# A change to a kernel

A Trainium2 kernel in raw Bass. Each change is traced through the code before it is run; then its result is given, and at the end why.

## The inputs

From the reference program:

~~~python
D_MODEL = 1024
BATCH = 1
SEQ = 256
DEPTH = 2
HEAD_DIM = 64
BLOCK = 128
ROPE_THETA = 10000.0
EPS = 1e-6
NEG = -1e30
N_BRANCH = 3
BRANCH_WIDTH = D_MODEL // 4
SB_HEADS = BRANCH_WIDTH // HEAD_DIM
MLA_HEADS = 4
MLA_V = BRANCH_WIDTH // MLA_HEADS
MLA_NOPE = 64
MLA_ROPE = 32
MLA_Q_LORA = D_MODEL // 4
MLA_KV_LORA = D_MODEL // 8
DIL_CONFIGS = ((128, 1), (512, 4), (2048, 16))
DIL_HEADS = BRANCH_WIDTH // HEAD_DIM
SB_COLS = 3 * SB_HEADS * HEAD_DIM
MLA_COLS = MLA_Q_LORA + MLA_KV_LORA + MLA_ROPE
DIL_COLS = len(DIL_CONFIGS) * 3 * DIL_HEADS * HEAD_DIM
GATE_COLS = N_BRANCH * D_MODEL
IN_COLS = SB_COLS + MLA_COLS + DIL_COLS + GATE_COLS
N_GROUPS = 4
EXPERTS_PER_GROUP = 4
N_EXPERTS = N_GROUPS * EXPERTS_PER_GROUP
TOP_K = 2
D_EXPERT = D_MODEL // 4
kernel_name = "hybrid_sb_mla_dilated_hmoe"
_drawn_inputs = setup_inputs
def setup_inputs(seed: int = 0) -> dict:
    key = jax.random.key(seed)
    ks = jax.random.split(key, 24)
    f32 = jnp.float32
    def nrm(k, shape, fan_in):
        return jax.random.normal(k, shape, f32) * (fan_in ** -0.5)
    def gain(k, shape):
        return 1.0 + 0.02 * jax.random.normal(k, shape, f32)
    x = jax.random.normal(ks[0], (BATCH, SEQ, D_MODEL), f32)
    offset = jax.random.randint(ks[1], (BATCH, 1), 0, 4096, dtype=jnp.int32)
    positions = offset + jnp.arange(SEQ, dtype=jnp.int32)[None, :]
    return {
        "x": x,
        "positions": positions,
        "g_mix": gain(ks[2], (DEPTH, D_MODEL)),
        "w_in": nrm(ks[3], (DEPTH, D_MODEL, IN_COLS), D_MODEL),
        "g_q_lat": gain(ks[4], (DEPTH, MLA_Q_LORA)),
        "w_uq": nrm(ks[5], (DEPTH, MLA_Q_LORA, MLA_HEADS * (MLA_NOPE + MLA_ROPE)), MLA_Q_LORA),
        "g_kv_lat": gain(ks[6], (DEPTH, MLA_KV_LORA)),
        "w_ukv": nrm(ks[7], (DEPTH, MLA_KV_LORA, MLA_HEADS * (MLA_NOPE + MLA_V)), MLA_KV_LORA),
        "w_branch": nrm(ks[8], (DEPTH, N_BRANCH, BRANCH_WIDTH, D_MODEL), BRANCH_WIDTH),
        "w_out": nrm(ks[9], (DEPTH, D_MODEL, D_MODEL), D_MODEL),
        "g_ffn": gain(ks[10], (DEPTH, D_MODEL)),
        "w_group_router": nrm(ks[11], (DEPTH, D_MODEL, N_GROUPS), D_MODEL),
        "b_group_router": 0.01 * jax.random.normal(ks[12], (DEPTH, N_GROUPS), f32),
        "w_expert_router": nrm(ks[13], (DEPTH, D_MODEL, N_EXPERTS), D_MODEL),
        "b_expert_router": 0.01 * jax.random.normal(ks[14], (DEPTH, N_EXPERTS), f32),
        "w_gate": nrm(ks[15], (DEPTH, N_EXPERTS, D_MODEL, D_EXPERT), D_MODEL),
        "w_up": nrm(ks[16], (DEPTH, N_EXPERTS, D_MODEL, D_EXPERT), D_MODEL),
        "w_down": nrm(ks[17], (DEPTH, N_EXPERTS, D_EXPERT, D_MODEL), D_EXPERT),
        "g_final": gain(ks[18], (D_MODEL,)),
    }
def setup_inputs(seed=0):
    import zlib
    import numpy as np
    out = dict(_drawn_inputs(seed))
    spreads = {}
    factors = {'g_q_lat': 8.0,
     'g_kv_lat': 6.711,
     'b_group_router': 3.814,
     'b_expert_router': 4.615,
     'g_final': 2.904}
    for name, (base, spread) in spreads.items():
        noise = np.random.default_rng([zlib.crc32(name.encode()), seed]).standard_normal(out[name].shape)
        drawn = base * np.exp(spread * noise) if base else spread * noise
        out[name] = __import__('jax').numpy.asarray(drawn.astype(out[name].dtype))
    for name, factor in factors.items():
        out[name] = (out[name] * factor).astype(out[name].dtype)
    return out
~~~

## The kernel

This version passes the check below. Parts that the changes do not touch are left out, as marked.

~~~python
import numpy as np
D_MODEL = 1024
SEQ = 256
DEPTH = 2
HEAD = 64
THETA = 10000.0
EPS = 1e-6
NEG = -1e30
P = 128
TILES = SEQ // P
CHUNKS = D_MODEL // P
BRANCHES = 3
WIDTH = D_MODEL // 4
HEADS = WIDTH // HEAD
NOPE, ROPE = 64, 32
MLA_QK = NOPE + ROPE
GROUPS, PER_GROUP = 4, 4
EXPERTS = GROUPS * PER_GROUP
DIL = ((128, 1), (512, 4), (2048, 16))
UNIT = CHUNKS * WIDTH
RAW_SLOTS = 4
SPLIT_SLOTS = 3
MIX = ["sbq", "sbk", "cq", "ckv", "sbv", "kr", "d0q", "d0k", "d0v", "uq", "d1q", "ukv",
       "d1k", "d1v", "d2q", "d2k", "d2v"]
# ... lines 25 to 27 left out
MIX_UNITS = len(MIX)
MOE = ["A0", "B0", "A1", "B1", "D0", "A2", "B2", "D1", "A3", "B3", "D2", "D3"]
MOE_SPLIT = [name for name in MOE if name[0] != "D"]
GROUP_UNITS = len(MOE_SPLIT)
MOE_UNITS = GROUPS * GROUP_UNITS
MOE_SLOTS = SPLIT_SLOTS + 1
DOWN_SLOTS = PER_GROUP
assert MIX_UNITS % RAW_SLOTS == MIX_UNITS % SPLIT_SLOTS == 0
assert GROUP_UNITS % RAW_SLOTS == GROUP_UNITS % MOE_SLOTS == 0
PJ = [(f"norm{c}", "dve") for c in range(4)]
# ... lines 38 to 49 left out
PJ_TOTAL = {who: sum(w == who for _, w in PJ) for who in ("act", "dve")}
LAST_FILL = [{"uq": "uq1", "ukv": "ukvv"}.get(name, f"{name}_3" if name[:6] == "branch" else name)
             for name in MIX[:-4]]
ROTATIONS = ["sw_kr", "sw_d0q", "sw_d0k", "sw_mq0", "sw_mq1", "sw_d1q", "sw_d1k", "sw_d2q", "sw_d2k"]
JOBS = [("mla", h, None) for h in range(HEADS)] + [("dil", h, b) for h in range(HEADS) for b in range(2)]
CONST = {}
# ... lines 56 to 60 left out
    CONST[_name] = (_at, _at + _n)
    _at += _n
CONST_COLS = _at
FRONT_COLS = CONST["before"][0]
# ... lines 65 to 71 stand in the diff
    from concourse import mybir
# ... lines 73 to 76 left out
    def place(name, shape, dtype=F32, at=None):
        size = 4 * int(np.prod(shape[1:]))
        if at is None:
            at = cursor[0]
            cursor[0] += (size + 31) // 32 * 32
        return nc.alloc_sbuf_tensor_at(name, shape, dtype, offset=at), at
    raw, _ = place("raw", [P, RAW_SLOTS, UNIT])
    w_hi, _ = place("w_hi", [P, SPLIT_SLOTS, UNIT], F32R)
    w_lo, _ = place("w_lo", [P, SPLIT_SLOTS, UNIT], F32R)
    xt, _ = place("xt", [P, TILES, D_MODEL])
# ... lines 87 to 91 left out
    hTf, hTf_at = place("hTf", [P, CHUNKS, SEQ])
    lat, _ = place("lat", [P, 3, SEQ], F32, hTf_at)
    lat_sq, _ = place("lat_sq", [P, 3, SEQ], F32, hTf_at + 3072)
    lat_diag, _ = place("lat_diag", [P, 4, P], F32, hTf_at + 6144)
    xgf, _ = place("xgf", [P, CHUNKS, P], F32, hTf_at)
    merged, _ = place("merged", [P, CHUNKS, SEQ], F32, hTf_at)
    hT_hi, hh_at = place("hT_hi", [P, CHUNKS, SEQ], F32R)
    hT_lo, hl_at = place("hT_lo", [P, CHUNKS, SEQ], F32R)
    m_hi, _ = place("m_hi", [P, CHUNKS, SEQ], F32R, hh_at)
    m_lo, _ = place("m_lo", [P, CHUNKS, SEQ], F32R, hl_at)
    xg_hi, _ = place("xg_hi", [P, CHUNKS, P], F32R, hh_at)
    xg_lo, _ = place("xg_lo", [P, CHUNKS, P], F32R, hh_at + 4096)
    y_hi, _ = place("y_hi", [P, D_MODEL], F32R, hl_at)
    y_lo, _ = place("y_lo", [P, D_MODEL], F32R, hl_at + 4096)
    cst, _ = place("cst", [P, CONST_COLS])
    all_params, _ = place("all_params", [P, DEPTH, PARAM_COLS])
    par, _ = place("par", [P, PARAM_COLS])
# ... lines 109 to 114 stand in the diff
    region = cursor[0]
    gates, gates_at = place("gates", [P, BRANCHES, CHUNKS, SEQ])
    sb_a, _ = place("sb_a", [P, 1536], F32, gates_at)
    sb_b, _ = place("sb_b", [P, 1536], F32, gates_at + 6144)
    sb_c, _ = place("sb_c", [P, 1536], F32, gates_at + 12288)
    lat_hi, _ = place("lat_hi", [P, 3, SEQ], F32R, gates_at + 18432)
    lat_lo, _ = place("lat_lo", [P, 3, SEQ], F32R, gates_at + 21504)
    dil_at = cursor[0]
    dq, dk, dv = ([place(f"d{g}{c}", [P, 2, SEQ])[0] for g in range(3)] for c in "qkv")
    mq, _ = place("mq", [P, HEADS, SEQ])
    mk, _ = place("mk", [P, HEADS, SEQ])
    mv, _ = place("mv", [P, TILES, WIDTH])
# ... lines 127 to 129 left out
    sbk, _ = place("sbk", [P, 2, SEQ])
    sbv, _ = place("sbv", [P, TILES, WIDTH])
# ... lines 132 to 138 stand in the diff
    full_turns, _ = place("full_turns", [P, 4, SEQ], F32, dil_at + 6144)
    end_mix = cursor[0]
    w_down, _ = place("w_down", [P, DOWN_SLOTS, UNIT], F32, dil_at)
    cursor[0] = region
    extra_hi, _ = place("extra_hi", [P, UNIT], F32R)
    extra_lo, _ = place("extra_lo", [P, UNIT], F32R)
    scomb, _ = place("scomb", [P, PER_GROUP])
    next_scomb, _ = place("next_scomb", [P, PER_GROUP])
    gcomb, _ = place("gcomb", [P, TILES, PER_GROUP])
    sel, _ = place("sel", [P, TILES, P])
    selT, _ = place("selT", [P, TILES, P], F32R)
    comb, _ = place("comb", [P, TILES, EXPERTS])
    slot_of, _ = place("slot_of", [P, TILES * GROUPS])
    logits, _ = place("logits", [P, TILES, GROUPS + EXPERTS])
    el, _ = place("el", [P, TILES, EXPERTS])
    r1, _ = place("r1", [P, TILES, EXPERTS])
    r2, _ = place("r2", [P, TILES, EXPERTS])
    hot1, _ = place("hot1", [P, TILES, EXPERTS])
    hot2, _ = place("hot2", [P, TILES, EXPERTS])
    ghot, _ = place("ghot", [P, TILES, GROUPS])
    g1, _ = place("g1", [P, TILES, GROUPS])
    th, _ = place("th", [P, 2, WIDTH])
# ... lines 161 to 171 stand in the diff
    ctx = ExitStack()
    with ctx:
        ps = ctx.enter_context(nc.psum_tensor("ps", [P, 8, 512], F32))
        def sem(name):
            return ctx.enter_context(nc.semaphore(name))
        OV = ps[:, 3, :]
        SC = ps[:, 4:6, :].rearrange("p b n -> p (b n)")
        TR = ps[:, 6:8, :].rearrange("p b n -> p (b n)")
        GU = [ps[:, 0, :], ps[:, 1, :]]
        HT = [ps[:, 2, 0:256], ps[:, 3, 0:256]]
        SELT, SCOMB = ps[:, 2, 256:512], ps[:, 3, 256:256 + PER_GROUP]
        TR2 = ps[:, 6:8, 0:256]
        def alone(eng, sem_, value):
            eng.wait_ge(sem_, value)
            eng.sem_inc(waits_carried, 1)
# ... lines 187 to 190 left out
        weights_landed = [sem(f"weights_landed{s}") for s in range(RAW_SLOTS)]
        x_landed, const_landed, params_landed = sem("x_landed"), sem("const_landed"), sem("params_landed")
        front_landed = sem("front_landed")
        down_landed = [sem(f"down_landed{s}") for s in range(DOWN_SLOTS)]
        pos_landed, gfin_landed, out_stored = sem("pos_landed"), sem("gfin_landed"), sem("out_stored")
        split_hi, split_lo = sem("split_hi"), sem("split_lo")
        out_used, a_used, d_used = sem("out_used"), sem("a_used"), sem("d_used")
        pj_full, pj_act, pj_dve = sem("pj_full"), sem("pj_act"), sem("pj_dve")
# ... lines 199 to 201 left out
        angles_ready, tables_ready = sem("angles_ready"), sem("tables_ready")
# ... lines 203 to 208 left out
        lat_sq_ready, lat_full, lat_var, lat_rstd = (sem("lat_sq_ready"), sem("lat_full"),
# ... lines 210 to 216 stand in the diff
        av_done = sem("av_done")
# ... lines 218 to 221 left out
        route_max, route_exp, ghot_ready, routed = (sem("route_max"), sem("route_exp"),
                                                    sem("ghot_ready"), sem("routed"))
        gcomb_ready, scomb_full, scomb_ready = sem("gcomb_ready"), sem("scomb_full"), sem("scomb_ready")
        next_scomb_ready = sem("next_scomb_ready")
        sel_ready, gather_full, selT_ready, xgf_ready = (sem("sel_ready"), sem("gather_full"),
# ... lines 227 to 233 stand in the diff
        block = ctx.enter_context(nc.Block())
        def slot_width(n):
            return FILL.get(MIX[n], UNIT) if n < MIX_UNITS else UNIT
        def pj_emptied(name):
            i = PJ_INDEX[name]
            who = PJ[i][1]
            return who, sum(w == who for _, w in PJ[:i + 1])
        def moe_slot(v):
            slot = v % MOE_SLOTS
            return (extra_hi[:, :], extra_lo[:, :]) if slot == SPLIT_SLOTS else (w_hi[:, slot, :], w_lo[:, slot, :])
# ... lines 244 to 298 left out
        def _(act):
            def split(u, width=UNIT, hi=None):
                slot = u % RAW_SLOTS
                hi = w_hi[:, u % SPLIT_SLOTS, :] if hi is None else hi
                act.wait_ge(weights_landed[slot], 16 * (landed + u // RAW_SLOTS + 1))
                act.activation(hi[:, 0:width], raw[:, slot, 0:width], ACT.Copy).then_inc(split_hi, 1)
# ... lines 305 to 318 left out
            with act.Fori(0, DEPTH) as layer:
# ... lines 320 to 324 left out
                def after(u):
                    if u < MIX_UNITS - 4:
                        full(LAST_FILL[u])
                    elif u < MIX_UNITS - 1:
                        act.wait_ge(out_used, layer * 3 + u - (MIX_UNITS - 4) + 1)
                    else:
                        act.wait_ge(mix_full, layer + 1)
                    split(u + SPLIT_SLOTS, slot_width(u + SPLIT_SLOTS))
# ... lines 333 to 362 left out
                after(4)
# ... lines 364 to 369 stand in the diff
                after(6)
# ... lines 371 to 415 left out
                for i in range(12):
# ... lines 417 to 420 left out
                    act.activation(gates[:, i // 4, 2 * (i % 4):2 * (i % 4) + 2, :], pj(f"gate{i}"), ACT.Tanh,
                                   scale=0.5).then_inc(pj_act, 1)
                    if i < 11:
                        exps(i + 1)
# ... lines 425 to 433 stand in the diff
                                   scale=0.5).then_inc(m_hi_ready, 1)
# ... lines 435 to 441 left out
                def gathered_high(q):
                    for i in range(2):
# ... lines 444 to 487 stand in the diff
                    one_pass(act.snap(before + 1))
                act.wait_ge(x_moe, end * GROUPS + 1)
                squares()
        @block.gpsimd
        def _(pool):
# ... lines 493 to 518 left out
            parts = [6.25, 0.033203125]
# ... lines 520 to 523 left out
            step(pool.tensor_scalar(tables[:, 2:4, :], tables[:, 2:4, :], 0.25 * two_pi, None, ALU.add))
# ... lines 525 to 537 stand in the diff
            steps = {"layer": 0}
# ... lines 539 to 547 left out
            def split(n, u, width=UNIT, slots=None):
                dve.wait_ge(split_hi, n + 1)
                hi, lo = slots or (w_hi[:, u % SPLIT_SLOTS, :], w_lo[:, u % SPLIT_SLOTS, :])
                dve.tensor_tensor(lo[:, 0:width], raw[:, u % RAW_SLOTS, 0:width],
                                  hi[:, 0:width].bitcast(F32), ALU.subtract).then_inc(split_lo, 1)
# ... lines 553 to 561 left out
            with dve.Fori(0, DEPTH) as layer:
# ... lines 563 to 567 left out
                def chain(ins):
                    link(ins, base)
                def full(name):
                    dve.wait_ge(pj_full, layer * len(PJ) + PJ_INDEX[name] + 1)
                def after(u):
                    split(first + u + SPLIT_SLOTS, u + SPLIT_SLOTS, slot_width(u + SPLIT_SLOTS))
                def scaled_transposes(prefix, gain, c):
                    full(f"{prefix}{c}")
                    g = param(gain)[:, 2 * c:2 * c + 2].unsqueeze(2).broadcast_to([P, 2, SEQ])
# ... lines 577 to 593 stand in the diff
                    dve.wait_ge(hT_hi_ready, layer * 4 + c + 1)
                    dve.tensor_tensor(hT_lo[:, 2 * c:2 * c + 2, :], hTf[:, 2 * c:2 * c + 2, :],
                                      hT_hi[:, 2 * c:2 * c + 2, :].bitcast(F32), ALU.subtract).then_inc(hT_ready, 1)
# ... lines 597 to 635 left out
                dve.tensor_scalar(stat[:, 58:60], OV[:, 2:4], 1.0 / P, EPS, ALU.mult,
                                  ALU.add).then_inc(lat_var, 1)
                after(6)
                dve.wait_ge(lat_rstd, layer + 1)
# ... lines 640 to 649 stand in the diff
# ... lines 650 to 657 left out
                for z, lo, hi, _ in blocks:
                    ins = dve.tensor_tensor(two(sb_b[:, lo:hi]), z, two(sb_b[:, lo:hi]), ALU.add)
# ... lines 660 to 671 stand in the diff
                    dve.tensor_tensor(o_lo[n][:, :, :], OV.rearrange("p (c t) -> p c t", c=2),
                                      o_hi[n][:, :, :].bitcast(F32), ALU.subtract).then_inc(o_ready, 1)
                rows = slice(0, MLA_QK)
# ... lines 675 to 692 stand in the diff
# ... lines 693 to 697 left out
                    rows = ((0, 128), (128, 384)) if kind == "mla" else ((0, w),)
# ... lines 699 to 732 left out
                for i in range(12):
# ... lines 734 to 740 left out
                    if i == 5:
                        for j in range(4):
                            merge(0, j)
# ... lines 744 to 751 stand in the diff
# ... lines 752 to 769 left out
                group_logits = logits[:, :, 0:GROUPS]
                def over(col, n):
                    return stat[:, col:col + 2].unsqueeze(2).broadcast_to([P, TILES, n])
                def first_largest(hot, values, top, tmp, n):
                    chain(dve.tensor_reduce(stat[:, top:top + 2], values, AX.X, ALU.max))
                    chain(dve.tensor_tensor(tmp, values, over(top, n), ALU.is_equal))
                    order = const(f"first{n}").unsqueeze(1).broadcast_to([P, TILES, n])
# ... lines 777 to 783 stand in the diff
                wide = lambda a: a.unsqueeze(3).broadcast_to([P, TILES, GROUPS, PER_GROUP])
# ... lines 785 to 811 left out
                def count_passes():
                    chain(dve.tensor_scalar(stat[:, 45:46], stat[:, 44:45], float(P), 1.0, ALU.is_gt, ALU.add))
                    chain(dve.tensor_tensor(rounds_f[:, :], rounds_f[:, :], stat[0:1, 45:46], ALU.add))
                    dve.tensor_copy(rounds[:, :], rounds_f[:, :]).then_inc(routed, 1)
# ... lines 816 to 822 stand in the diff
                    dve.tensor_copy(gcomb[:, :, :],
                                    comb[:, :, bass.ds(g * PER_GROUP, PER_GROUP)]).then_inc(gcomb_ready, 1)
                def gathered(q, i):
                    dve.wait_ge(gather_full, 2 * q + i + 1)
                    gain = param("g_ffn")[:, 4 * i:4 * i + 4].unsqueeze(2).broadcast_to([P, 4, P])
                    dve.tensor_tensor(xgf[:, 4 * i:4 * i + 4, :],
                                      TR[:, 512 * i:512 * (i + 1)].rearrange("p (c s) -> p c s", s=P), gain,
                                      ALU.mult).then_inc(xgf_ready, 1)
                def low_gathered(q, i):
                    dve.wait_ge(xg_hi_ready, 2 * q + i + 1)
# ... lines 833 to 841 stand in the diff
                            dve.wait_ge(scomb_ready, q + 1)
                        dve.wait_ge(th_ready, q * PER_GROUP + e + 1)
                        dve.scalar_tensor_tensor(out=hid[:, e % 2, :], in0=th[:, e % 2, :], scalar=1.0,
                                                 in1=GU[e % 2][:, 0:WIDTH], op0=ALU.add,
                                                 op1=ALU.mult).then_inc(dve_gchain, 1)
                        dve.wait_ge(dve_gchain, q * PER_GROUP + e + 1)
# ... lines 848 to 863 stand in the diff
                        if e == 2 and not last:
# ... lines 865 to 869 left out
                    if not last:
                        low_gathered(q + 1, 0)
                        low_gathered(q + 1, 1)
                        dve.wait_ge(hid_ready, q * PER_GROUP + PER_GROUP)
                        dve.wait_ge(next_scomb_ready, next_scombs + 1)
# ... lines 875 to 904 stand in the diff
                    one_pass(dve.snap(before + 1))
            dve.wait_ge(rstd_ready, 2 * DEPTH + 1)
# ... lines 907 to 912 left out
        def _(pe):
            def product(out_, lhs, rhs, start, stop, **kw):
                pe.matmul(out_, lhs[1], rhs[0], start=start, stop=False, **kw)
                pe.matmul(out_, lhs[0], rhs[1], start=False, stop=False, **kw)
                return pe.matmul(out_, lhs[0], rhs[0], start=False, stop=stop, **kw)
# ... lines 918 to 926 left out
            with pe.Fori(0, DEPTH) as layer:
# ... lines 928 to 958 left out
                def features(name, wait=None):
                    project(MIX.index(name), [(name, [(0, P, 0), (P, P, SEQ)])], WIDTH, wait=wait)
# ... lines 961 to 1005 left out
# ... lines 1006 to 1015 stand in the diff
                    pe.matmul(SC[:, i * 512:(i + 1) * 512], const("later"), near[:, i * 512:(i + 1) * 512],
# ... lines 1017 to 1145 left out
                for k in range(CHUNKS):
                    if k % 2 == 0:
                        pe.wait_ge(pj_dve, layer * PJ_TOTAL["dve"] + pj_emptied(f"moe_norm{k // 2}")[1])
                    for t, acc in enumerate((b, OV)):
                        ins = pe.matmul(acc[:, 0:GROUPS + EXPERTS], hTf[:, k, t * P:(t + 1) * P], router[:, k, :],
                                        start=k == 0, stop=k == CHUNKS - 1)
# ... lines 1152 to 1162 stand in the diff
                    if isinstance(g, int):
                        pe.wait_ge(hn_ready, layer * 2 + 2)
# ... lines 1165 to 1171 stand in the diff
# ... lines 1172 to 1190 left out
                def group(r, g, last):
                    q = pe.snap(r * GROUPS + g)
                    def transposed_hidden(e):
# ... lines 1194 to 1196 left out
                        for f in range(2):
                            ins = pe.transpose(HT[e % 2][:, f * P:(f + 1) * P], hid[:, e % 2, f * P:(f + 1) * P],
# ... lines 1199 to 1214 stand in the diff
                            gate_up(q, "A", e)
# ... lines 1216 to 1227 left out
                    for t, acc in enumerate((TR, SC)):
                        for n in range(2):
                            half_ = slice(n * 512, (n + 1) * 512)
# ... lines 1231 to 1244 stand in the diff
                    one_pass(pe.snap(before + 1))
# ... lines 1246 to 1270 left out
    for dim, rows, lo in ((HEAD, P, 0), (ROPE, MLA_QK, NOPE)):
# ... lines 1272 to 1306 left out
    for layer in range(DEPTH):
# ... lines 1308 to 1366 left out
~~~

## The check

Each version is built for the chip and then run in the instruction-level simulator with its race detector on. The run must end, and the outputs must be finite and agree with the reference within bounds. A version can fail by a data race, a semaphore race, a deadlock, NaN or inf, wrong values, a read of memory that it has not written, or a refusal by the build. The simulator fills memory that was never written with NaN and refuses most reads of bytes that still belong to an earlier tile. The race detector takes semaphore waits and drains, with what follows from them, as order. Queue order serves between TensorE's matmuls and transposes, except in the row-tile case below; on another engine it does not order a compute instruction's write after an earlier compute instruction's read, whatever the distance. It also counts as data races, when nothing orders them, two engines on one PSUM bank and 32-partition quadrant, reads included; two matmuls from different row tiles of one tiling mode into one bank and quadrant; and two Pool instructions in which different Q7 cores both read or both write the same 16 partitions, the cores being counted from each operand's start partition. A wait on an engine's compute instruction covers its earlier compute instructions. Most reads of SBUF or PSUM bytes last written under another tensor's name are refused, padding included.

## Change 1, to the kernel above

~~~diff
--- before.py
+++ after.py
@@ -65,7 +65,7 @@
 PARAM = {"g_mix": (0, 8), "g_ffn": (8, 16), "g_q": (16, 18), "g_kv": (18, 19), "router": (19, 179),
          "bias": (179, 199)}
 PARAM_COLS = 199
-DVE_LAYER_STEPS = 65
+DVE_LAYER_STEPS = 55
 ACT_LAYER_STEPS = 2
 def build(nc, x, positions, mix_weights, moe_weights, params, g_final, constants, out):
     import concourse.bass as bass
@@ -109,6 +109,7 @@
     gfin, _ = place("gfin", [P, D_MODEL])
     tables, _ = place("tables", [P, 4, SEQ])
     rope = {k: tables[:, i, :] for i, k in enumerate(("sin64", "sin96", "cos64", "cos96"))}
+    exact_cst, _ = place("exact_cst", [P, 3, P], F32R)
     stat, _ = place("stat", [P, 64])
     rounds_f, _ = place("rounds_f", [1, 1])
     rounds, _ = place("rounds", [1, 1], I32)
@@ -132,7 +133,8 @@
     probs, _ = place("probs", [P, 2, 768], F32, sbq_at)
     pT, pT_at = place("pT", [P, 6, P])
     kr, _ = place("kr", [P, SEQ], F32, pT_at)
-    rope_tmp, _ = place("rope_tmp", [P, 2, SEQ], F32, pT_at + 1024)
+    rope_tmp = [place("rope_tmp0", [P, 2, SEQ], F32, pT_at + 1024)[0],
+                place("rope_tmp1", [P, 2, SEQ], F32, hTf_at + 3072)[0]]
     pos_i, _ = place("pos_i", [P, SEQ], I32, dil_at)
     pos_f, _ = place("pos_f", [P, SEQ], F32, dil_at + 1024)
     turns, _ = place("turns", [P, 4, SEQ], F32, dil_at + 2048)
@@ -161,11 +163,17 @@
     assert cursor[0] <= dil_at, (cursor[0], dil_at)
     cursor[0] = dil_at + 4 * DOWN_SLOTS * UNIT
     hid, _ = place("hid", [P, 2, WIDTH])
-    hidT, _ = place("hidT", [P, 2, 2, P])
+    hidT, _ = place("hidT", [P, 2, P])
+    hidT_hi, _ = place("hidT_hi", [P, 2, P], F32R)
+    hidT_lo, _ = place("hidT_lo", [P, 2, P], F32R)
+    down_hi = [place("down_hi0", [P, D_MODEL], F32R)[0], place("down_hi1", [P, D_MODEL], F32R, hTf_at + 4096)[0]]
+    down_lo, _ = place("down_lo", [P, DOWN_SLOTS, UNIT], F32R, dil_at)
     assert max(end_mix, cursor[0]) <= nc.sbuf_usable_end, (end_mix, cursor[0], nc.sbuf_usable_end)
     def const(name, rows=P):
         a, b = CONST[name]
         return cst[0:rows, a:b]
+    def exact(name):
+        return exact_cst[:, ("ident", "before", "ones").index(name), :]
     def param(name):
         a, b = PARAM[name]
         return par[:, a:b]
@@ -210,7 +218,8 @@
                                                      sem("lat_var"), sem("lat_rstd"))
         diag_ready, lat_spread = sem("diag_ready"), sem("lat_spread")
         lat_normed, lat_hi_ready, lat_ready = sem("lat_normed"), sem("lat_hi_ready"), sem("lat_ready")
-        roped = sem("roped")
+        kr_roped = sem("kr_roped")
+        roped, rope_chain = sem("roped"), sem("rope_chain")
         sc_full, max_ready, exp_ready, probs_ready = (sem("sc_full"), sem("max_ready"),
                                                       sem("exp_ready"), sem("probs_ready"))
         tr_full, pT_ready = sem("tr_full"), sem("pT_ready")
@@ -227,7 +236,8 @@
                                                          sem("selT_ready"), sem("xgf_ready"))
         xg_hi_ready, xg_ready = sem("xg_hi_ready"), sem("xg_ready")
         gu_full, th_ready, hid_ready, ht_full = sem("gu_full"), sem("th_ready"), sem("hid_ready"), sem("ht_full")
-        hidT_ready = sem("hidT_ready")
+        hidT_hi_ready, hidT_lo_ready, hidT_ready = sem("hidT_hi_ready"), sem("hidT_lo_ready"), sem("hidT_ready")
+        down_hi_ready, down_ready = sem("down_hi_ready"), sem("down_ready")
         y_full, y_hi_ready, y_ready, scatter_full, x_moe = (sem("y_full"), sem("y_hi_ready"), sem("y_ready"),
                                                             sem("scatter_full"), sem("x_moe"))
         out_ready, waits_carried = sem("out_ready"), sem("waits_carried")
@@ -364,6 +374,10 @@
                 copy("sbv", sbv[:, :, :])
                 after(5)
                 with act.If(1 - layer):
+                    act.wait_ge(front_landed, 16)
+                    act.wait_ge(const_landed, 16)
+                    for name in ("ident", "before", "ones"):
+                        act.activation(exact(name), const(name), ACT.Copy)
                     act.wait_ge(angles_ready, 1)
                     act.activation(tables[:, :, :], tables[:, :, :], ACT.Sin).then_inc(tables_ready, 1)
                 copy("kr", kr[0:MLA_QK, :], pj("kr")[0:MLA_QK, 0:SEQ])
@@ -425,9 +439,9 @@
                     out_of_transposes(i)
                     if i == 5:
                         after(MIX.index("branch0"))
-                after(MIX.index("branch1"))
                 act.wait_ge(ov_full, layer * BRANCHES + 3)
                 act.activation(o_hi[2][:, :, :], OV, ACT.Copy).then_inc(o_hi_ready, 1)
+                after(MIX.index("branch1"))
                 for j in range(4):
                     act.wait_ge(merged_done, layer * 4 + j + 1)
                     act.activation(m_hi[:, 2 * j:2 * j + 2, :], merged[:, 2 * j:2 * j + 2, :], ACT.Copy,
@@ -444,44 +458,59 @@
                         act.wait_ge(xgf_ready, 2 * q + i + 1)
                         act.activation(xg_hi[:, 4 * i:4 * i + 4, :], xgf[:, 4 * i:4 * i + 4, :],
                                        ACT.Copy).then_inc(xg_hi_ready, 1)
+                def ahead(q, v):
+                    n = v + SPLIT_SLOTS
+                    landed = act.snap((layer + 1) * (MIX_UNITS // RAW_SLOTS) + q * (GROUP_UNITS // RAW_SLOTS))
+                    act.wait_ge(weights_landed[n % RAW_SLOTS], 16 * (landed + n // RAW_SLOTS + 1))
+                    act.activation(moe_slot(n)[0], raw[:, n % RAW_SLOTS, :], ACT.Copy).then_inc(split_hi, 1)
                 def group(r, g, last):
                     q = act.snap(r * GROUPS + g)
-                    landed = act.snap((layer + 1) * (MIX_UNITS // RAW_SLOTS) + q * (GROUP_UNITS // RAW_SLOTS))
-                    def ahead(v):
-                        n = v + SPLIT_SLOTS
-                        act.wait_ge(weights_landed[n % RAW_SLOTS], 16 * (landed + n // RAW_SLOTS + 1))
-                        act.activation(moe_slot(n)[0], raw[:, n % RAW_SLOTS, :], ACT.Copy).then_inc(split_hi, 1)
                     def tanh(e):
                         act.wait_ge(gu_full, q * PER_GROUP + e + 1)
                         act.activation(th[:, e % 2, :], GU[e % 2][:, 0:WIDTH], ACT.Tanh,
                                        scale=0.5).then_inc(th_ready, 1)
                     def transposed_hidden(e):
                         act.wait_ge(ht_full, q * PER_GROUP + e + 1)
-                        act.activation(hidT[:, e % 2, :, :], HT[e % 2], ACT.Copy).then_inc(hidT_ready, 1)
-                    ahead(0)
+                        if e % 2 == 0:
+                            act.activation(hidT_hi[:, :, :], HT[0], ACT.Copy).then_inc(hidT_hi_ready, 1)
+                        else:
+                            act.activation(hidT[:, :, :], HT[1], ACT.Copy).then_inc(hidT_ready, 1)
+                    def high_down(e):
+                        act.wait_ge(down_landed[e], 16 * (q + 1))
+                        for f in range(2):
+                            ins = act.activation(down_hi[f][:, :], w_down[:, e, f * D_MODEL:(f + 1) * D_MODEL], ACT.Copy)
+                        ins.then_inc(down_hi_ready, 1)
+                    high_down(0)
                     for e in range(PER_GROUP):
                         act.wait_ge(a_used, q * PER_GROUP + e + 1)
                         if e >= 1:
                             transposed_hidden(e - 1)
-                        ahead(2 * e + 1)
+                        if e >= 1:
+                            ahead(q, 2 * e + 1)
                         tanh(e)
                         if e == 0:
                             act.activation(selT[:, :, :], SELT, ACT.Copy).then_inc(selT_ready, 1)
+                            ahead(q, 1)
                         if e < PER_GROUP - 1:
-                            ahead(2 * e + 2)
+                            ahead(q, 2 * e + 2)
+                        if e == 2:
+                            high_down(2)
                     if not last:
                         gathered_high(q + 1)
                     transposed_hidden(PER_GROUP - 1)
+                    if not last:
+                        ahead(q, GROUP_UNITS)
                     act.wait_ge(y_full, q + 1)
                     act.activation(y_hi[:, :], SC[:, :], ACT.Copy).then_inc(y_hi_ready, 1)
-                def one_pass(r):
+                def one_pass(r, first_of_layer=False):
                     gathered_high(r * GROUPS)
-                    if r is before:
+                    if first_of_layer:
                         route_exponentials()
+                    ahead(act.snap(r * GROUPS), 0)
                     with act.Fori(0, GROUPS - 1) as g:
                         group(r, g, False)
                     group(r, GROUPS - 1, True)
-                one_pass(before)
+                one_pass(before, True)
                 alone(act, routed, layer + 2)
                 end = act.value_load(rounds[0:1, 0:1], min_val=0, max_val=2 * DEPTH)
                 with act.If(end - before - 1):
@@ -525,13 +554,53 @@
             pool.tensor_scalar(tables[:, :, :], tables[:, :, :], 3.1415925, -3.1415925, ALU.min,
                                ALU.max).then_inc(angles_ready, 1)
             with pool.Fori(0, DEPTH) as layer:
+                alone(pool, routed, layer + 1)
+                before = pool.value_load(rounds[0:1, 0:1], min_val=0, max_val=2 * DEPTH)
+                def rotate(name, dst, use, rows, cos):
+                    i = ROTATIONS.index(name)
+                    if i == 1:
+                        alone(pool, roped, layer * len(ROTATIONS) + 1)
+                    alone(pool, pj_act, layer * PJ_TOTAL["act"] + pj_emptied(use)[1])
+                    alone(pool, tables_ready, 1)
+                    h = dst.shape[1]
+                    table = rope[cos][rows, :].unsqueeze(1).broadcast_to([dst.shape[0], h, SEQ])
+                    alone(pool, pj_dve, layer * PJ_TOTAL["dve"] + pj_emptied(name)[1])
+                    pool.tensor_tensor(dst, dst, table, ALU.mult).then_inc(rope_chain, 1)
+                    alone(pool, rope_chain, layer * len(ROTATIONS) + i + 1)
+                    return pool.tensor_tensor(dst, dst, rope_tmp[i % 2][rows, 0:h, :], ALU.add)
                 pool.wait_ge(lat_var, layer + 1)
                 rsqrt(stat[:, 60:64], stat[:, 56:60], const("minus_half")).then_inc(lat_rstd, 1)
+                rows = slice(0, MLA_QK)
+                rotate("sw_kr", kr[rows, :].unsqueeze(1), "kr", rows, "cos96").then_inc(kr_roped, 1)
+                alone(pool, kr_roped, layer + 1)
+                pool.tensor_copy(mk[NOPE:MLA_QK, :, :],
+                                 kr[NOPE:MLA_QK, :].unsqueeze(1).broadcast_to([ROPE, HEADS, SEQ])).then_inc(roped, 1)
+                for name, dst in (("d0q", dq[0]), ("d0k", dk[0])):
+                    rotate(f"sw_{name}", dst[:, :, :], name, slice(0, P), "cos64").then_inc(roped, 1)
+                for i in range(2):
+                    rotate(f"sw_mq{i}", mq[rows, 2 * i:2 * i + 2, :], f"uq{i}", rows, "cos96").then_inc(roped, 1)
+                for name, dst in (("d1q", dq[1]), ("d1k", dk[1]), ("d2q", dq[2]), ("d2k", dk[2])):
+                    rotate(f"sw_{name}", dst[:, :, :], name, slice(0, P), "cos64").then_inc(roped, 1)
                 for j in range(4):
                     alone(pool, pj_dve, layer * PJ_TOTAL["dve"] + pj_emptied(f"branch1_{j}")[1])
                     m = merged[:, 2 * j:2 * j + 2, :]
                     pool.tensor_tensor(m, m, gates[:, 1, 2 * j:2 * j + 2, :], ALU.add).then_inc(pair_merged, 1)
                 norm_rstd(layer * 2 + 1)
+                def low_downs(r):
+                    with pool.Fori(0, GROUPS) as g:
+                        q = pool.snap(r * GROUPS + g)
+                        for i, e in enumerate((0, 2)):
+                            alone(pool, down_hi_ready, 2 * q + i + 1)
+                            for f in range(2):
+                                cols = slice(f * D_MODEL, (f + 1) * D_MODEL)
+                                ins = pool.tensor_tensor(down_lo[:, e, cols], w_down[:, e, cols],
+                                                         down_hi[f][:, :].bitcast(F32), ALU.subtract)
+                            ins.then_inc(down_ready, 1)
+                low_downs(before)
+                alone(pool, routed, layer + 2)
+                end = pool.value_load(rounds[0:1, 0:1], min_val=0, max_val=2 * DEPTH)
+                with pool.If(end - before - 1):
+                    low_downs(pool.snap(before + 1))
                 norm_rstd(layer * 2 + 2)
         @block.vector
         def _(dve):
@@ -577,17 +646,16 @@
                     dve.tensor_tensor(hTf[:, 2 * c:2 * c + 2, :],
                                       pj(f"{prefix}{c}").rearrange("p (c t) -> p c t", c=2), g,
                                       ALU.mult).then_inc(pj_dve, 1)
-                def rotate(name, dst, rows, width, cos, sin):
+                def rotate(name, rows, width, sin):
                     full(name)
                     dve.wait_ge(tables_ready, 1)
-                    if name != ROTATIONS[0]:
-                        dve.wait_ge(roped, layer * len(ROTATIONS) + ROTATIONS.index(name))
+                    i = ROTATIONS.index(name)
+                    if i >= 2:
+                        dve.wait_ge(roped, layer * len(ROTATIONS) + i - 1)
+                    h = width // SEQ
                     swapped = pj(name)[rows, 0:width].rearrange("p (h t) -> p h t", t=SEQ)
-                    h = width // SEQ
-                    table = lambda k: rope[k][rows, :].unsqueeze(1).broadcast_to([dst.shape[0], h, SEQ])
-                    dve.tensor_tensor(rope_tmp[rows, 0:h, :], swapped, table(sin), ALU.mult).then_inc(pj_dve, 1)
-                    chain(dve.tensor_tensor(dst, dst, table(cos), ALU.mult))
-                    return dve.tensor_tensor(dst, dst, rope_tmp[rows, 0:h, :], ALU.add)
+                    table = rope[sin][rows, :].unsqueeze(1).broadcast_to([rows.stop - rows.start, h, SEQ])
+                    dve.tensor_tensor(rope_tmp[i % 2][rows, 0:h, :], swapped, table, ALU.mult).then_inc(pj_dve, 1)
                 chain(dve.tensor_copy(par[:, :], all_params[:, layer, :]))
                 normed(layer * 2).then_inc(hn_ready, 1)
                 def low_hT(c):
@@ -640,10 +708,7 @@
                 for i in range(4):
                     ins = dve.tensor_scalar(lat_diag[:, i, :], const("ident"), stat[:, 60 + i:61 + i], None, ALU.mult)
                 ins.then_inc(diag_ready, 1)
-                rows = slice(0, MLA_QK)
-                chain(rotate("sw_kr", kr[rows, :].unsqueeze(1), rows, SEQ, "cos96", "sin96"))
-                dve.tensor_copy(mk[NOPE:MLA_QK, :, :],
-                                kr[NOPE:MLA_QK, :].unsqueeze(1).broadcast_to([ROPE, HEADS, SEQ])).then_inc(roped, 1)
+                rotate("sw_kr", slice(0, MLA_QK), SEQ, "sin96")
                 dve.wait_ge(lat_spread, layer + 1)
                 for c in range(3):
                     gain = param("g_q")[:, c:c + 1] if c < 2 else param("g_kv")
@@ -660,12 +725,12 @@
                 ins.then_inc(logw_ready, 1)
                 after(8)
                 rows = slice(0, P)
-                rotate("sw_d0q", dq[0][:, :, :], rows, 512, "cos64", "sin64").then_inc(roped, 1)
+                rotate("sw_d0q", rows, 512, "sin64")
                 dve.wait_ge(wexp_ready, layer + 1)
                 for z, lo, hi, w in blocks:
                     ins = strict(sb_b, lo, hi, w)
                 ins.then_inc(w_ready, 1)
-                rotate("sw_d0k", dk[0][:, :, :], rows, 512, "cos64", "sin64").then_inc(roped, 1)
+                rotate("sw_d0k", rows, 512, "sin64")
                 after(9)
                 def low_o(n):
                     dve.wait_ge(o_hi_ready, layer * BRANCHES + n + 1)
@@ -675,18 +740,18 @@
                 low_o(0)
                 after(10)
                 for i in range(2):
-                    rotate(f"sw_mq{i}", mq[rows, 2 * i:2 * i + 2, :], rows, 512, "cos96", "sin96").then_inc(roped, 1)
+                    rotate(f"sw_mq{i}", rows, 512, "sin96")
                 after(11)
                 rows = slice(0, P)
                 after(12)
-                rotate("sw_d1q", dq[1][:, :, :], rows, 512, "cos64", "sin64").then_inc(roped, 1)
+                rotate("sw_d1q", rows, 512, "sin64")
                 after(13)
                 after(14)
-                rotate("sw_d1k", dk[1][:, :, :], rows, 512, "cos64", "sin64").then_inc(roped, 1)
+                rotate("sw_d1k", rows, 512, "sin64")
                 after(15)
-                rotate("sw_d2q", dq[2][:, :, :], rows, 512, "cos64", "sin64").then_inc(roped, 1)
+                rotate("sw_d2q", rows, 512, "sin64")
                 after(16)
-                rotate("sw_d2k", dk[2][:, :, :], rows, 512, "cos64", "sin64").then_inc(roped, 1)
+                rotate("sw_d2k", rows, 512, "sin64")
                 def masked(j):
                     kind, h, b = JOBS[j]
                     dve.wait_ge(sc_full, layer * len(JOBS) + j + 1)
@@ -744,8 +809,8 @@
                         after(MIX.index("branch0"))
                 for j in range(4):
                     merge(1, j)
+                low_o(2)
                 after(MIX.index("branch1"))
-                low_o(2)
                 for j in range(4):
                     merge(2, j)
                     if j >= 1:
@@ -777,7 +842,7 @@
                     chain(dve.tensor_tensor(tmp, tmp, order, ALU.mult))
                     chain(dve.tensor_reduce(stat[:, 34:36], tmp, AX.X, ALU.max))
                     return dve.tensor_tensor(hot, tmp, over(34, n), ALU.is_equal)
-                first_largest(ghot[:, :, :], group_logits, 32, g1[:, :, :], GROUPS).then_inc(ghot_ready, 1)
+                first_largest(ghot[:, :, :].bitcast(F32R), group_logits, 32, g1[:, :, :], GROUPS).then_inc(ghot_ready, 1)
                 dve.wait_ge(ghot_ready, layer + 1)
                 dve.tensor_tensor(g1[:, :, :], group_logits, over(32, GROUPS), ALU.subtract)
                 by_group = lambda a: a.rearrange("p t (g e) -> p t g e", e=PER_GROUP)
@@ -816,7 +881,7 @@
                     assert steps["layer"] == DVE_LAYER_STEPS, steps
                 def select(g):
                     for t in range(TILES):
-                        ins = dve.tensor_scalar(sel[:, t, :], const("iota"),
+                        ins = dve.tensor_scalar(sel[:, t, :].bitcast(F32R), const("iota"),
                                                 slot_of[:, bass.ds(g + t * GROUPS, 1)], None, ALU.is_equal)
                     ins.then_inc(sel_ready, 1)
                 def group_weights(g):
@@ -833,9 +898,11 @@
                     half_ = slice(4 * i, 4 * i + 4)
                     dve.tensor_tensor(xg_lo[:, half_, :], xgf[:, half_, :], xg_hi[:, half_, :].bitcast(F32),
                                       ALU.subtract).then_inc(xg_ready, 1)
+                def ahead(q, v):
+                    n = v + SPLIT_SLOTS
+                    split((layer + 1) * MIX_UNITS + q * GROUP_UNITS + n, n, slots=moe_slot(n))
                 def group(r, g, last):
                     q = dve.snap(r * GROUPS + g)
-                    first = dve.snap((layer + 1) * MIX_UNITS + q * GROUP_UNITS)
                     next_scombs = dve.snap(r * (GROUPS - 1) + g)
                     def hidden(e):
                         if e == 0:
@@ -848,16 +915,21 @@
                         dve.scalar_tensor_tensor(out=hid[:, e % 2, :], in0=hid[:, e % 2, :],
                                                  scalar=scomb[:, e:e + 1], in1=GU[e % 2][:, WIDTH:2 * WIDTH],
                                                  op0=ALU.mult, op1=ALU.mult).then_inc(hid_ready, 1)
-                    def ahead(v):
-                        n = v + SPLIT_SLOTS
-                        split(first + n, n, slots=moe_slot(n))
-                    ahead(0)
-                    for e in range(PER_GROUP):
-                        ahead(2 * e + 1)
+                    def low_hidden(e):
+                        dve.wait_ge(hidT_hi_ready, 2 * q + e // 2 + 1)
+                        dve.tensor_tensor(hidT_lo[:, :, :], HT[0].rearrange("p (c s) -> p c s", s=P),
+                                          hidT_hi[:, :, :].bitcast(F32), ALU.subtract).then_inc(hidT_lo_ready, 1)
+                    hidden(0)
+                    ahead(q, 1)
+                    ahead(q, 2)
+                    for e in range(1, PER_GROUP):
+                        if e in (1, 3):
+                            low_hidden(e - 1)
+                        ahead(q, 2 * e + 1)
                         if e == PER_GROUP - 1:
                             break
                         hidden(e)
-                        ahead(2 * e + 2)
+                        ahead(q, 2 * e + 2)
                         if e == 1 and not last:
                             select(g + 1)
                             group_weights(g + 1)
@@ -875,30 +947,33 @@
                         dve.tensor_copy(scomb[:, :], next_scomb[:, :]).then_inc(scomb_ready, 1)
                     dve.wait_ge(y_hi_ready, q + 1)
                     dve.tensor_tensor(y_lo[:, :], SC, y_hi[:, :].bitcast(F32), ALU.subtract).then_inc(y_ready, 1)
+                    if not last:
+                        ahead(q, GROUP_UNITS)
                     dve.wait_ge(scatter_full, q + 1)
                     dve.tensor_tensor(xt[:, 0, :], xt[:, 0, :], TR, ALU.add)
                     dve.tensor_tensor(xt[:, 1, :], xt[:, 1, :], SC, ALU.add).then_inc(x_moe, 1)
-                def one_pass(r):
+                def one_pass(r, first_of_layer=False):
                     q = dve.snap(r * GROUPS)
                     select(0)
-                    if r is before:
+                    if first_of_layer:
                         top_two()
                     for i in range(2):
                         gathered(q, i)
                         low_gathered(q, i)
-                    if r is before:
+                    if first_of_layer:
                         token_weights()
                     group_weights(0)
                     dve.wait_ge(scomb_full, q + 1)
                     dve.tensor_copy(scomb[:, :], SCOMB).then_inc(scomb_ready, 1)
-                    if r is before:
+                    if first_of_layer:
                         count_passes()
+                    ahead(q, 0)
                     with dve.Fori(0, GROUPS - 1) as g:
                         group(r, g, False)
                     group(r, GROUPS - 1, True)
                     dve.tensor_scalar(slot_of[:, :], slot_of[:, :], -float(P), None, ALU.add).then_inc(dve_pchain, 1)
                     alone(dve, dve_pchain, r + 1)
-                one_pass(before)
+                one_pass(before, True)
                 alone(dve, routed, layer + 2)
                 end = dve.value_load(rounds[0:1, 0:1], min_val=0, max_val=2 * DEPTH)
                 with dve.If(end - before - 1):
@@ -1006,10 +1081,10 @@
                 ins.then_inc(lat_full, 1)
                 features("d0q")
                 swap("kr", kr[0:MLA_QK, :], MLA_QK, "swap96")
+                features("d0k")
                 pe.wait_ge(diag_ready, layer + 1)
                 pe.matmul(OV, const("ones"), lat_diag[:, :, :].rearrange("p a b -> p (a b)"), start=True,
                           stop=True).then_inc(lat_spread, 1)
-                features("d0k")
                 pe.wait_ge(strict_ready, layer + 1)
                 near, far = sb_c[:, 0:1024], sb_c[:, 1024:1536]
                 for i in range(2):
@@ -1152,11 +1227,12 @@
                 ins.then_inc(pj_full, 1)
                 pe.wait_ge(ghot_ready, layer + 1)
                 b = bank("rank")
-                pe.matmul(b[:, 0:4], const("before"), ghot[:, 0, :], start=True, stop=True)
-                pe.matmul(b[:, 4:8], const("ones"), ghot[:, 0, :], start=True, stop=False)
-                pe.matmul(b[:, 4:8], const("before"), ghot[:, 1, :], start=False, stop=True)
-                pe.matmul(b[:, 8:12], const("ones"), ghot[:, 0, :], start=True, stop=False)
-                pe.matmul(b[:, 8:12], const("ones"), ghot[:, 1, :], start=False, stop=True).then_inc(pj_full, 1)
+                for cols, parts in (((0, 4), (("before", 0),)), ((4, 8), (("ones", 0), ("before", 1))),
+                                    ((8, 12), (("ones", 0), ("ones", 1)))):
+                    for i, (name, t) in enumerate(parts):
+                        ins = pe.matmul(b[:, cols[0]:cols[1]], exact(name), ghot[:, t, :].bitcast(F32R), start=i == 0,
+                                        stop=i == len(parts) - 1)
+                ins.then_inc(pj_full, 1)
                 def gather(r, g):
                     q = pe.snap(r * GROUPS + g)
                     pe.wait_ge(sel_ready, q + 1)
@@ -1165,7 +1241,7 @@
                     else:
                         pe.wait_ge(x_moe, q)
                     for t in range(TILES):
-                        pe.transpose(SELT[:, t * P:(t + 1) * P], sel[:, t, :], const("ident"))
+                        pe.matmul(SELT[:, t * P:(t + 1) * P], sel[:, t, :].bitcast(F32R), exact("ident"), start=True, stop=True)
                     for c in range(CHUNKS):
                         for t in range(TILES):
                             ins = pe.matmul(TR[:, c * P:(c + 1) * P], hn[:, t, c * P:(c + 1) * P], sel[:, t, :],
@@ -1199,16 +1275,26 @@
                                                const("ident"))
                         ins.then_inc(ht_full, 1)
                     def down(e):
-                        pe.wait_ge(hidT_ready, q * PER_GROUP + e + 1)
+                        if e % 2 == 0:
+                            pe.wait_ge(hidT_lo_ready, 2 * q + e // 2 + 1)
+                        else:
+                            pe.wait_ge(hidT_ready, 2 * q + e // 2 + 1)
                         if e == 0:
                             pe.wait_ge(x_moe, q + 1)
-                        pe.wait_ge(down_landed[e], 16 * (q + 1))
-                        w = w_down[:, e, :].rearrange("p (k n) -> p k n", n=D_MODEL)
+                        if e % 2 == 0:
+                            pe.wait_ge(down_ready, 2 * q + e // 2 + 1)
+                        else:
+                            pe.wait_ge(down_landed[e], 16 * (q + 1))
                         for f in range(2):
                             for n in range(2):
                                 cols = slice(n * 512, (n + 1) * 512)
-                                ins = pe.matmul(SC[:, cols], hidT[:, e % 2, f, :], w[:, f, cols],
-                                                start=(e, f) == (0, 0), stop=(e, f) == (3, 1))
+                                rows = slice(f * D_MODEL + n * 512, f * D_MODEL + (n + 1) * 512)
+                                start, stop = (e, f) == (0, 0), (e, f) == (3, 1)
+                                if e % 2 == 0:
+                                    ins = product(SC[:, cols], (hidT_hi[:, f, :], hidT_lo[:, f, :]),
+                                                  (down_hi[f][:, cols], down_lo[:, e, rows]), start, stop)
+                                else:
+                                    ins = pe.matmul(SC[:, cols], hidT[:, f, :], w_down[:, e, rows], start=start, stop=stop)
                         ins.then_inc(d_used if e < 3 else y_full, 1)
                     for e in range(PER_GROUP):
                         if e >= 1:
@@ -1231,14 +1317,14 @@
                             pe.matmul(acc[:, half_], selT[:, t, :], y_lo[:, half_], start=True, stop=False)
                             ins = pe.matmul(acc[:, half_], selT[:, t, :], y_hi[:, half_], start=False, stop=True)
                     ins.then_inc(scatter_full, 1)
-                def one_pass(r):
+                def one_pass(r, first_of_layer=False):
                     gather(r, 0)
                     gate_up(pe.snap(r * GROUPS), "A", 0)
                     slot_weights(r, 0)
                     with pe.Fori(0, GROUPS - 1) as g:
                         group(r, g, False)
                     group(r, GROUPS - 1, True)
-                one_pass(before)
+                one_pass(before, True)
                 alone(pe, routed, layer + 2)
                 end = pe.value_load(rounds[0:1, 0:1], min_val=0, max_val=2 * DEPTH)
                 with pe.If(end - before - 1):
~~~

### Trace

Step 1. Inventory, in the diff's order.
- Constant 65 to 55.
- `exact_cst`, 1536 bytes of F32R.
- `rope_tmp` becomes two buffers, the second at hTf+3072..5120.
- `hidT` is narrowed; `hidT_hi`, `hidT_lo`, `down_hi[0]`, `down_hi[1]` (hTf+4096..8192) and `down_lo` (over `w_down`) appear.
- `exact()` helper; semaphores `kr_roped`, `rope_chain`, `hidT_hi_ready`, `hidT_lo_ready`, `down_hi_ready`, `down_ready`.
- ACT: exact copies, `after(branch1)` moved, group reordered, `high_down`.
- Pool: the cosine half of nine rotations, the `mk` copy, `low_downs`.
- DVE: sine half only, `low_o(2)` moved, F32R writes of `ghot` and `sel`, `low_hidden`, `ahead` reordered.
- PE: `d0k` before `lat_spread`, F32R rank and selection products, split `down` for e = 0 and 2.

Step 2. Is 55 right? Nine `rotate` calls each lose the chained cosine multiply, and the outer `chain(rotate("sw_kr"...))` goes too: 10 links. 65 - 10 = 55. The assertion agrees.

Step 3. Is `exact_cst` written before use? ACT waits `front_landed` and `const_landed`, copies all three matrices, then increments `tables_ready` on a later activation, which covers them. DVE waits `tables_ready` in `rotate`, long before `ghot_ready`, and PE waits that before `exact("before")`. The ident product follows on the same queue. Layer 1 reuses the bytes.

Step 4. Rotation counts. For i = 0, DVE writes `rope_tmp[0]` and increments `pj_dve`; Pool waits that count, multiplies, waits `rope_chain` 9L+1, adds and increments `kr_roped`. It waits on that before copying `kr[64:96]`. That copy begins at partition 64, so core 0 serves what core 4 served before. The wait covers the first handover. The return handover at i = 1 is covered by `alone(pool, roped, layer * 9 + 1)`.
For i = 2, DVE waits `roped` 9L+1, Pool's end of i = 0, before rewriting buffer 0. For i = 5 the target is 9L+4, the end of i = 3. For i = 8 it is 9L+7, the end of i = 6. No buffer is overwritten while Pool still reads it.

Step 5. Does `rope_tmp[1]` hit live data? Bytes 3072..5120 lie in `lat_sq` (3072..6144), clear of `lat` and of `lat_diag` at 6144. i = 1 comes after DVE has consumed `lat_full`, so the statistics matmuls have read `lat_sq`. Later `merged` overwrites these bytes, and DVE has only waited for the end of i = 6. Likewise `pT` covers `rope_tmp[0]`, which Pool reads at i = 8. The order must come from waits on `roped` ahead of those writes, which are among omitted lines. The semaphore still rises nine per layer in the old order, so an existing wait for the whole count would cover both. The printed lines neither show nor refute it.

Step 6. Does swapping `d0k` and `lat_spread` make a cycle? Unit 7 is split by `after(4)`, before DVE's `after(6)`. The DVE work ahead of `wait_ge(lat_spread)` is `rotate("sw_kr")`, which PE has already supplied, and Pool's part does not block DVE at i = 0. No printed wait closes a cycle.

Step 7. Down weights. ACT waits `down_landed[0]` 16(q+1), writes both `down_hi` halves and raises `down_hi_ready` to 2q+1. Pool waits 2q+1, reads `w_down` columns and writes the same columns as `down_lo`, so f = 1 remains untouched under its old name. PE waits `down_ready` 2q+1. e = 2 uses 2q+2. The element order, `f*1024+n*512`, matches. `product` receives (hi, lo) on both sides, and start is true only for (0,0) in each column half.

Step 8. Is `down_hi` rewritten too early? `high_down(2)` follows `tanh(2)`, which waits `gu_full` 4q+3. Matmuls complete in program order, as "TensorE: Matmul & The Clock Gate" states. `down(0)` belongs to iteration 1 if the omitted loop body keeps the evident order, so it is finished. `down(0)` waited on Pool's subtraction, closing Pool's read too. The next group's `high_down(0)` follows `y_full`.
`down_hi[1]` does not touch `xgf` (0..4096). Its first write follows `xgf_ready`, hence `gather_full`, hence the router products reading `hTf`.

Step 9. Could waiting for D0 at group start hang? The load order is A0, B0, A1, B1, D0. Unit 3 needs raw slot 3, freed by splitting the previous unit 7. ACT's `ahead(q, 8)` handles n = 11, whose landed target is base + 3, the next group's B1. Its slot 11 % 4 = 3 held B3, read before `ht_full` for e = 3. So the four units ahead of D0 have landed in raw before `high_down(0)`. The first group does the same through `ahead(q, 0)`, n = 3. The last group omits n = 11 and a second pass supplies it once.

Step 10. DVE and ACT order in a group. e = 0: ACT tanh, `selT`, n = 4, n = 5; DVE hidden(0), n = 4, n = 5. e = 1: ACT transposes 0 and splits n = 6; DVE waits `hidT_hi_ready` 2q+1, then n = 6. e = 3: both handle transpose 2, then n = 10. The sequences match, so `split_hi` counts agree and no wait points forward.

Step 11. PSUM bank 2 holds HT[0] and SELT. "PSUM — Partial Sum Buffer" makes any two engines there collide, reads included. DVE's subtraction follows ACT's read by `hidT_hi_ready`. PE's next gather waits `sel_ready`, which DVE issues after `low_hidden(0)`. After transpose 2, `down(2)` waits `hidT_lo_ready`; B3 goes to bank 1 and transpose 3 to bank 3. Single `hidT` is rewritten at e = 3 after `down(1)`, earlier on PE than transpose 3.

Step 12. F32R operands. `ghot` and `sel` are written through F32R views with 0 or 1, and the exact matrices are cast by ACT. Selection is sel.T @ identity, the same transpose. The rank groups keep their former columns and order.

Step 13. Pool's `rounds` reads follow `routed` L+1 and L+2. The next DVE write follows `lat_rstd`, which Pool raises after reading. Pool repeats `low_downs` under the same If condition as the other engines.

Step 14. Moves around branch1: ACT and DVE both handle o[2] first. DVE has already done all `merge(1, j)`, so the banks drain.

Step 15. Space: at least 1536 bytes are added; the total cannot be formed from the printed lines.

Step 16. Nothing printed fails. The riskiest accesses are Pool's late reads of `rope_tmp` against `pT` and `merged`, resting on omitted waits on `roped`. Next come space and the omitted PE loop order. Of the visible new accesses, DVE's read of bank 2 is riskiest, closed by `pe.wait_ge(hidT_lo_ready, ...)`. A pass is the likelier forecast, with a data race as the main alternative.

Verdict before the run: it passes the check (chance of passing: 70 in 100).

### Result

The version passed the check.

## Why change 1 passed

A near version read memory that it had not written, or went out of bounds:

~~~text
RuntimeError: Attempt to read data for sbuf tensor cst_r_73 (id: 30) accessed memory that's potentially conflicting with
  - cst_72 (line 82, 
~~~

From that version to this one:

~~~diff
--- before.py
+++ after.py
@@ -104,6 +104,5 @@
     y_hi, _ = place("y_hi", [P, D_MODEL], F32R, hl_at)
     y_lo, _ = place("y_lo", [P, D_MODEL], F32R, hl_at + 4096)
-    cst, cst_at = place("cst", [P, CONST_COLS])
-    cst_r, _ = place("cst_r", [P, CONST_COLS], F32R, cst_at)
+    cst, _ = place("cst", [P, CONST_COLS])
     all_params, _ = place("all_params", [P, DEPTH, PARAM_COLS])
     par, _ = place("par", [P, PARAM_COLS])
@@ -111,4 +110,5 @@
     tables, _ = place("tables", [P, 4, SEQ])
     rope = {k: tables[:, i, :] for i, k in enumerate(("sin64", "sin96", "cos64", "cos96"))}
+    exact_cst, _ = place("exact_cst", [P, 3, P], F32R)
     stat, _ = place("stat", [P, 64])
     rounds_f, _ = place("rounds_f", [1, 1])
@@ -148,6 +148,5 @@
     next_scomb, _ = place("next_scomb", [P, PER_GROUP])
     gcomb, _ = place("gcomb", [P, TILES, PER_GROUP])
-    sel, sel_at = place("sel", [P, TILES, P])
-    sel_r, _ = place("sel_r", [P, TILES, P], F32R, sel_at)
+    sel, _ = place("sel", [P, TILES, P])
     selT, _ = place("selT", [P, TILES, P], F32R)
     comb, _ = place("comb", [P, TILES, EXPERTS])
@@ -159,6 +158,5 @@
     hot1, _ = place("hot1", [P, TILES, EXPERTS])
     hot2, _ = place("hot2", [P, TILES, EXPERTS])
-    ghot, ghot_at = place("ghot", [P, TILES, GROUPS])
-    ghot_r, _ = place("ghot_r", [P, TILES, GROUPS], F32R, ghot_at)
+    ghot, _ = place("ghot", [P, TILES, GROUPS])
     g1, _ = place("g1", [P, TILES, GROUPS])
     th, _ = place("th", [P, 2, WIDTH])
@@ -176,6 +174,5 @@
         return cst[0:rows, a:b]
     def exact(name):
-        a, b = CONST[name]
-        return cst_r[:, a:b]
+        return exact_cst[:, ("ident", "before", "ones").index(name), :]
     def param(name):
         a, b = PARAM[name]
@@ -378,4 +375,8 @@
                 after(5)
                 with act.If(1 - layer):
+                    act.wait_ge(front_landed, 16)
+                    act.wait_ge(const_landed, 16)
+                    for name in ("ident", "before", "ones"):
+                        act.activation(exact(name), const(name), ACT.Copy)
                     act.wait_ge(angles_ready, 1)
                     act.activation(tables[:, :, :], tables[:, :, :], ACT.Sin).then_inc(tables_ready, 1)
@@ -842,5 +843,5 @@
                     chain(dve.tensor_reduce(stat[:, 34:36], tmp, AX.X, ALU.max))
                     return dve.tensor_tensor(hot, tmp, over(34, n), ALU.is_equal)
-                first_largest(ghot[:, :, :], group_logits, 32, g1[:, :, :], GROUPS).then_inc(ghot_ready, 1)
+                first_largest(ghot[:, :, :].bitcast(F32R), group_logits, 32, g1[:, :, :], GROUPS).then_inc(ghot_ready, 1)
                 dve.wait_ge(ghot_ready, layer + 1)
                 dve.tensor_tensor(g1[:, :, :], group_logits, over(32, GROUPS), ALU.subtract)
@@ -881,5 +882,5 @@
                 def select(g):
                     for t in range(TILES):
-                        ins = dve.tensor_scalar(sel[:, t, :], const("iota"),
+                        ins = dve.tensor_scalar(sel[:, t, :].bitcast(F32R), const("iota"),
                                                 slot_of[:, bass.ds(g + t * GROUPS, 1)], None, ALU.is_equal)
                     ins.then_inc(sel_ready, 1)
@@ -1230,5 +1231,5 @@
                                     ((8, 12), (("ones", 0), ("ones", 1)))):
                     for i, (name, t) in enumerate(parts):
-                        ins = pe.matmul(b[:, cols[0]:cols[1]], exact(name), ghot_r[:, t, :], start=i == 0,
+                        ins = pe.matmul(b[:, cols[0]:cols[1]], exact(name), ghot[:, t, :].bitcast(F32R), start=i == 0,
                                         stop=i == len(parts) - 1)
                 ins.then_inc(pj_full, 1)
@@ -1241,5 +1242,5 @@
                         pe.wait_ge(x_moe, q)
                     for t in range(TILES):
-                        pe.matmul(SELT[:, t * P:(t + 1) * P], sel_r[:, t, :], exact("ident"), start=True, stop=True)
+                        pe.matmul(SELT[:, t * P:(t + 1) * P], sel[:, t, :].bitcast(F32R), exact("ident"), start=True, stop=True)
                     for c in range(CHUNKS):
                         for t in range(TILES):
~~~

The easiest place to break was the new F32R operands on TensorE. The near version placed `cst_r` over `cst` with `place("cst_r", [P, CONST_COLS], F32R, cst_at)`, and its `exact` returned `cst_r[:, a:b]`. In the printed lines nothing wrote under the name `cst_r`. The message refuses a read of `cst_r` because the bytes conflict with `cst`. The rule is the check's: "Most reads of SBUF or PSUM bytes last written under another tensor's name are refused". The refused instruction is likely a matmul taking `exact(...)`; the message does not name it.

This version gives the matrices their own bytes, `exact_cst`. ACT fills them by `act.activation(exact(name), const(name), ACT.Copy)` after waiting for `front_landed` and `const_landed`. The order reaches TensorE through the later activation's `tables_ready`, DVE's wait on it in `rotate`, and `ghot_ready`, which DVE raises later and PE awaits before the rank products. The selection matmuls follow on the PE queue.

`sel_r` and `ghot_r` were the same kind of alias: DVE wrote `sel` and `ghot`, while PE read the other names. They would likely have been refused next (not run). Now write and read share one tensor: `sel[:, t, :].bitcast(F32R)` and `ghot[:, t, :].bitcast(F32R)`.

The trace in hindsight. The forecast was right. Step 3 decided it: `exact_cst` has its own writer and an ordered path to its readers. Step 12 adds the F32R views, but neither step states the name rule that the near version broke, and step 16 ranked `rope_tmp` and bank 2 as riskier.

Recounted: 65 - 10 = 55; `roped` rises by 9 a layer; `rope_tmp[1]` covers bytes 3072..5120.

Steps 5, 8 and 15 leaned on left-out lines: the waits on `roped`, PE's loop order, and the space total. Step 11 also needs that loop order for the next gather. The pass settles the space. For the simulator's runs, it also settles that no race was reported on those reads; it settles nothing about the chip.

To carry over. When a change adds an F32R operand over existing bytes, check under which tensor's name those bytes were last written: for most reads a second `place` at the same offset needs its own writer, while a `bitcast` of one tensor keeps the name.
